# A change to a kernel

A Trainium2 kernel in raw Bass. Each change is traced through the code before it is run; then its result is given, and at the end why.

## The inputs

From the reference program:

~~~python
D_MODEL = 1024
BATCH = 1
SEQ = 128
DEPTH = 1
DEC_BATCH = 1
DEC_SEQ = 128
PAST_LEN = 128
GRID_W = 64
POOL_WIDTH = 512
POOL_GROUPS = 4
POOL_GROUP_DIM = POOL_WIDTH // POOL_GROUPS
POOL_WINDOWS = (2, 4, 8, 16)
RWKV_WIDTH = 512
RWKV_HEAD_SIZE = 64
RWKV_HEADS = RWKV_WIDTH // RWKV_HEAD_SIZE
DECAY_LORA = 64
AAA_LORA = 64
GATE_LORA = 128
N_EXPERTS = 32
TOP_K = 4
D_FF = 1024
SWIGLU_ALPHA = 1.702
SWIGLU_LIMIT = 7.0
RMS_EPS = 1e-6
GN_EPS = 1e-5 * RWKV_HEAD_SIZE
N_MOD = 6
OFF_R = POOL_WIDTH
OFF_MERGE = OFF_R + 3 * RWKV_WIDTH + 2 * DECAY_LORA + 2 * AAA_LORA + GATE_LORA
IN_COLS = OFF_MERGE + 2 * D_MODEL
SHIFT_COLS = OFF_MERGE - OFF_R
kernel_name = "pool_birwkv7_moe_prefix_dit"
~~~

The reference program's inputs, by name, type and shape:

~~~text
x_prompt: float32 [1, 128, 1024]
x_sample: float32 [1, 128, 1024]
state_fwd: float32 [1, 1, 8, 64, 64]
state_bwd: float32 [1, 1, 8, 64, 64]
c: float32 [1, 1024]
c_ctx: float32 [1024]
w_mod: float32 [1, 1024, 6144]
b_mod: float32 [1, 6144]
norm_mix_w: float32 [1, 1024]
w_in: float32 [1, 1024, 4480]
b_merge: float32 [1, 2048]
pool_w: float32 [1, 4, 128, 128]
pool_scale: float32 [1, 512]
w_pool_out: float32 [1, 512, 1024]
shift_mu: float32 [1, 1920]
decay_w0: float32 [1, 2, 512]
decay_w2: float32 [1, 2, 64, 512]
iclr_a0: float32 [1, 2, 512]
iclr_a2: float32 [1, 2, 64, 512]
gate_w2: float32 [1, 128, 512]
k_k: float32 [1, 512]
k_a: float32 [1, 512]
r_k: float32 [1, 8, 64]
ln_x_w: float32 [1, 512]
ln_x_b: float32 [1, 512]
w_rwkv_out: float32 [1, 512, 1024]
w_o: float32 [1, 1024, 1024]
norm_ffn_w: float32 [1, 1024]
router_w: float32 [1, 1024, 32]
router_b: float32 [1, 32]
expert_w_gu: float32 [1, 32, 1024, 2048]
expert_b_gu: float32 [1, 32, 2048]
expert_w_down: float32 [1, 32, 1024, 1024]
expert_b_down: float32 [1, 32, 1024]
norm_final_w: float32 [1024]
~~~

## The kernel

This version passes the check below. Parts that the changes do not touch are left out, as marked.

~~~python
import concourse.bass as bass
from concourse import mybir
from contextlib import ExitStack
F32 = mybir.dt.float32
I32 = mybir.dt.int32
U32 = mybir.dt.uint32
ALU = mybir.AluOpType
ACT = mybir.ActivationFunctionType
AX = mybir.AxisListType
P = 128
D = 1024
T = 128
NS = 2
TT = NS * T
KT = D // P
POOLW = 512
RW = 512
NT = RW // P
HS = 64
GRID_W = 64
RCOLS = 3 * RW + 3 * P
RTILES = RCOLS // P
OFF_M = POOLW + RCOLS
WINDOWS = (2, 4, 8, 16)
NE = 32
FF = 1024
SLOTS = 64
EXTRA = 16
ITEMS = NE + EXTRA + 1
DECAY = 0.6065306597126334
LIMIT = 7.0
ALPHA = 1.702
RMS_EPS = 1e-6
GN_EPS = 1e-5 * HS
RING = 12
FRING = 8
CW = 2048
GU_CHUNKS = KT
DN_CHUNKS = 4
def front_chunks():
    out = [("w_mod", 256 * i, 256) for i in range(8)]
    out += [("w_in", POOLW + 256 * i, 256) for i in range(RTILES // 2)] + [("w_in", OFF_M - P, P)]
    out += [("w_in", 0, 256), ("w_in", 256, 256)]
    out += [("w_mod", 2048 + 256 * i, 256) for i in range(16)]
    out += [("w_in", OFF_M + 256 * i, 256) for i in range(8)]
    out += [("w_pool_out", 512 * i, 512) for i in range(2)]
    out += [("w_rwkv_out", 512 * i, 512) for i in range(2)]
    out += [("w_o", 256 * i, 256) for i in range(4)]
    return out
MG = 4
MW = 256
CHUNKS = front_chunks()
NF = len(CHUNKS)
C_MODA, C_RWKV, C_POOL, C_MODB, C_MERGE, C_POUT, C_ROUT, C_WO = 0, 8, 16, 18, 34, 42, 44, 46
def released(c):
    if c < C_RWKV:
        return "moda_mm", c // MG + 1
    if c < C_POOL:
        return "proj_done", min(2 * (c - C_RWKV) + 2, RTILES)
    if c < C_MODB:
        return "pu_mm", c - C_POOL + 1
    if c < C_MERGE:
        return "modb_mm", (c - C_MODB) // MG + 1
    if c < C_POUT:
        return "merge_mm", 2 * (c - C_MERGE) + 2
    if c < C_ROUT:
        return "pout_mm", 4 * (c - C_POUT) + 4
    if c < C_WO:
        return "rout_mm", 4 * (c - C_ROUT) + 4
    return "wo_mm", 2 * (c - C_WO) + 2
def slot_of(c):
    return c % FRING if c < C_POUT else (6, 7, 0, 1, 4, 5, 2, 3)[c - C_POUT]
def freed(c):
    if c < C_POUT:
        return released(c - FRING)
    if c < C_WO:
        return released(C_MERGE + (c - C_POUT) + 4)
    return (("kq_mm", 4), ("kq_mm", 8), ("rout_used", KT), ("rout_used", KT))[c - C_WO]
USE = [sum(slot_of(b) == slot_of(c) for b in range(c + 1)) for c in range(NF)]
FRONT_USES = [sum(slot_of(c) == s for c in range(NF)) for s in range(RING)]
def trunk_kernel(nc, A, O, scratch):
    ctx = ExitStack()
    sems = {}
    def S(name):
        if name not in sems:
            sems[name] = ctx.enter_context(nc.semaphore(name))
        return sems[name]
    def sb(name, shape, dt=F32):
        return ctx.enter_context(nc.sbuf_tensor(name, shape, dt))
    ring = sb("ring", [P, RING, CW])
    ident = sb("ident", [P, P])
    ones = sb("ones", [P, P])
    upp = sb("upp", [P, P])
# ... lines 94 to 99 left out
    eidx = sb("eidx", [P, P])
# ... lines 101 to 108 left out
    cpad = sb("cpad", [P, KT, 32])
# ... lines 110 to 130 left out
    vt = sb("vt", [P, NS, RW])
# ... lines 132 to 168 left out
    W_M, W_X, W_AT, W_XT = 0, 1, 2, 3
    def kqm(g):
        return ring[:, 8 + g, 0:1024].rearrange("p (i k t) -> p i k t", i=4, k=2)
# ... lines 172 to 175 left out
    area = qr[:].rearrange("p d s c k t -> p (d s c k t)")
    merge = ring[:, 2:4, :].rearrange("p g (m t) -> p (g m) t", m=KT)
    x2t = bt[:].rearrange("p d s c t -> p (d s c t)").rearrange("p (s c) -> p s c", s=NS)
    xn2 = x2t
    ms = kt_[:].rearrange("p d s c t -> p (d s c t)").rearrange("p (m t) -> p m t", m=KT)
    gbc = pr[:, 0:8, :].rearrange("p m t -> p (m t)").rearrange("p (s c) -> p s c", s=NS)
    bgu = area[0:NE, 0:2048]
    bdn = area[0:NE, 2048:3072]
    rtw = sb("rtw", [P, KT, NE])
    rtb = sb("rtb", [NE, 1])
    wbuf = area[:, 3072:4096]
# ... lines 187 to 193 left out
    pwt = kk[:].rearrange("p c t -> p (c t)")[:, 512:768].rearrange("p (i t) -> p i t", i=NS)
    p2 = vt[:, 0, 0:256].rearrange("p (i s) -> p i s", i=NS)
    pw = vt[:, 0, 256:512].rearrange("p (i s) -> p i s", i=NS)
    sele = vt[0:NE, 1, 0:SLOTS]
    lg = sb("lg", [P, NS, NE])
    top8 = sb("top8", [P, NS, 8])
    idx8 = sb("idx8", [P, NS, 8], U32)
# ... lines 201 to 203 left out
    sel = sb("sel", [P, NS, NE])
# ... lines 205 to 208 left out
    gf = gate[:].rearrange("p c t -> p (c t)")
    oh4 = gf[:, 512:768].rearrange("p (s j e) -> p s j e", s=NS, j=4)
    cw4 = gf[:, 768:1024].rearrange("p (s j e) -> p s j e", s=NS, j=4)
    combT = vt[0:NE, 1, SLOTS:SLOTS + TT]
    cnt = sb("cnt", [NE, 8])
    fl = sb("fl", [NE, 3])
    posc = sb("posc", [NE, 3])
    oh16 = sb("oh16", [NE, 3, EXTRA])
    e16 = sb("e16", [NE, 2, EXTRA])
    item = sb("item", [1, ITEMS + 1], I32)
    base = sb("base", [P, ITEMS])
    fstat = sb("fstat", [P, 4])
    banks = [ctx.enter_context(nc.psum_tensor(f"bank{i}", [P, 512], F32)) for i in range(8)]
    def ring_in(c):
        _, _, n = CHUNKS[c]
        rt = min(KT, CW // n)
        return ring[:, slot_of(c), 0:rt * n].rearrange("p (k n) -> p k n", k=rt)
    def arrived(eng, c):
        eng.wait_ge(S(f"slot{slot_of(c)}_full"), 16 * USE[c])
    rwv = {n: A[n] for n in ("w_in", "w_mod", "w_pool_out", "w_rwkv_out", "w_o")}
    XB = [(0, 1), (2, 3)]
    PB = [banks[0], banks[5], banks[6], banks[7]]
    ZB = [0, 6, 1, 0]
    CB = [6, 2, 0]
    def unit_bank(u):
        return banks[5 + 2 * (u % 2)][:, 0:TT]
    FILL = [[("R", 0), ("R", 1), ("X", 0), ("X", 1)], [("R", 2)], [("R", 3), ("X", 2)], [("X", 3), ("M", 0), ("M", 1)],
            [("M", m) for m in range(2, 5)], [("M", m) for m in range(5, 7)], [("M", m) for m in range(7, 9)],
            [("M", m) for m in range(9, 16)]]
    AFTER = {n: i + 1 for names in (
        ("prmT", "xnT", "prbT", "pcnt", "pooled", "mixed", "gate", "norm", "vt", "s0", "inorm", "rk"),
        ("grow", "mean", "var", "istd", "xn2T", "logits", "lg", "x2", "rank", "combT", "pos", "list")) for i, n in enumerate(names)}
    IDENT, ZEROS, MASKS, LISTS = 1, 2, 3, 4
    NSTEP = 24
    BKSTEP = (7, 11)
    UNITS = [u for part in FILL for u in part]
    block = ctx.enter_context(nc.Block())
    @block.sync
    def _(sp):
        sp.dma_start(x[:, 0, :], A["x_prompt"][0]).then_inc(S("x_in"), 16)
        sp.dma_start(x[:, 1, :], A["x_sample"][0]).then_inc(S("x_in"), 16)
        def rows(dst, at, ap, n, s):
            sp.dma_start(dst[at:at + n, :], ap).then_inc(S(s), 16)
        def r128(ap):
            return ap.rearrange("(n p) -> n p", p=P)
# ... lines 254 to 257 left out
        rows(rows_a, 72, r128(A["norm_ffn_w"][0]), 8, "rows_a_in")
        rows(rows_a, 80, r128(A["b_merge"][0]), 16, "rows_a_in")
        def chunk(c):
            name, c0, n = CHUNKS[c]
            if c >= FRING:
                name_, count = freed(c)
                sp.wait_ge(S(name_), count)
            src = rwv[name][0].rearrange("(k p) n -> p k n", p=P)[:, :, c0:c0 + n]
            sp.dma_start(ring_in(c), src).then_inc(S(f"slot{slot_of(c)}_full"), 16)
        for c in range(8):
            chunk(c)
# ... lines 269 to 293 left out
        def expert_chunk(e, j):
            if j < GU_CHUNKS:
                src, dst = A["expert_w_gu"][0][bass.ds(e, 1), j * P:(j + 1) * P, :], ring[:, j, :]
                src = src.rearrange("o p n -> (o p) n")
            else:
                r = 2 * P * (j - GU_CHUNKS)
                src = A["expert_w_down"][0][bass.ds(e, 1), r:r + 2 * P, :].rearrange("o (i p) n -> p (o i) n", i=2)
                dst = ring[:, j, :].rearrange("p (i n) -> p i n", i=2)
            sp.dma_start(dst, src).then_inc(S(f"slot{j}_full"), 16)
# ... lines 303 to 320 left out
    def _(pool):
        g = nc.gpsimd
        n = [0]
        def step(ins):
            n[0] += 1
            ins.then_inc(S("pool_step"), 1)
            pool.wait_ge(S("pool_step"), n[0])
        def signal(ins, name, count):
            ins.then_inc(S(name), 1)
            pool.wait_ge(S(name), count)
        def keep(dst, src, pattern, op, fill, b=0, cm=1):
            step(g.affine_select(out=dst, in_=src, compare_op=op, fill=fill, base=b, pattern=pattern,
                                 channel_multiplier=cm))
        def build_spread(n):
            step(g.memset(spread, 0.0))
            signal(g.affine_select(out=spread.rearrange("p q (h c) -> p q h c", h=2), in_=spread.rearrange("p q (h c) -> p q h c", h=2),
                                   compare_op=ALU.not_equal, fill=1.0, base=0, pattern=[[-2, NT], [-1, 2], [0, HS]],
                                   channel_multiplier=1), "spread_ready", n)
# ... lines 339 to 392 left out
        pool.wait_ge(S("grow_ready"), 1)
        pool.dma_start(scratch.rearrange("g s (k p) -> (g s k) p", p=P), grow).then_inc(S("gates_out"), 16)
        pool.wait_ge(S("gates_out"), 16)
        for s in range(NS):
            for gr in range(4):
                n_ = 4 * s + gr
                pool.wait_ge(S("ma_ready"), n_ + 1)
                idb = ident[:].unsqueeze(1).to_broadcast([P, 4, P])
                signal(g.tensor_tensor(work[:, gr, W_X, :, :], idb, work[:, gr, W_M, :, :], ALU.subtract), "xa_ready", n_ + 1)
            if s == 1:
                pool.wait_ge(S("btm_ready"), 2)
                pool.wait_ge(S("bf_ready"), 2)
                build_spread(2)
        pool.wait_ge(S("y_mm"), 4)
        for gi in range(2):
            if gi:
                pool.wait_ge(S("wo_used"), 8)
            for s in range(NS):
                pool.dma_start(gbc[:, s, :], scratch[gi, s:s + 1, :].to_broadcast([P, D])).then_inc(S("gbc_in"), 16)
            if gi == 0:
                pool.dma_start(bgu, A["expert_b_gu"][0]).then_inc(S("bgu_in"), 16)
                pool.dma_start(bdn, A["expert_b_down"][0]).then_inc(S("bdn_in"), 16)
                pool.dma_start(wbuf, A["norm_final_w"].rearrange("(a n) -> a n", a=1).to_broadcast([P, D])).then_inc(S("wfin_in"), 16)
    @block.tensor
    def _(pe):
        mm = nc.tensor.matmul
        tr = nc.tensor.transpose
        pe.wait_ge(S("consts_ready"), IDENT)
        pe.wait_ge(S("rows_a_in"), 96)
        tr(banks[0][:, 0:96], rows_a[:], ident[0:96, 0:96]).then_inc(S("front_mm"), 1)
        for s in range(NS):
            pe.wait_ge(S("xn_ready"), s + 1)
            for k in range(KT):
                b = banks[1 + k // 2]
                last = tr(b[:, (k % 2) * TT + s * T:(k % 2) * TT + (s + 1) * T], xn[:, s, k * P:(k + 1) * P], ident[:])
        last.then_inc(S("front_mm"), 1)
        def mod_rows(c0, out, done):
            for j in range(MG):
                arrived(pe, c0 + j)
            for k in range(KT):
                for j in range(MG):
                    last = mm(out[32 * j:32 * (j + 1), :], cpad[:, k, :], ring_in(c0 + j)[:, k, :], start=(k == 0), stop=(k == KT - 1))
            last.then_inc(S(done), 1)
        def mod_turn(rows, out, done):
            for h in range(2):
                last = tr(out[:, h * P:(h + 1) * P], rows[:, h * P:(h + 1) * P], ident[:])
            last.then_inc(S(done), 1)
        pe.wait_ge(S("cpad_ready"), 1)
        for g in range(2):
            mod_rows(C_MODA + MG * g, unit_bank(g), "moda_mm")
        for g in range(2):
            pe.wait_ge(S("mrow_ready"), g + 1)
            mod_turn(mrow_a[:, g, :], banks[6][:, g * MW:(g + 1) * MW], "modat_mm")
        pe.wait_ge(S("rows_b_in"), 160)
        tr(banks[0][:, 128:183], rows_b[:], ident[0:55, 0:55]).then_inc(S("front_mm"), 1)
        fills = [0]
        def fill(part):
            for kind, i in FILL[part]:
                u = fills[0]
                if u >= 2:
                    pe.wait_ge(S("fill_used"), u - 1)
                if kind == "R":
                    mod_rows(C_MODB + MG * i, unit_bank(u), "modb_mm")
                elif kind == "X":
                    pe.wait_ge(S("fill_used"), UNITS.index(("R", i)) + 1)
                    mod_turn(mrow_b[:, i, :], unit_bank(u), "modbt_mm")
                else:
                    c = C_MERGE + i // 2
                    arrived(pe, c)
                    for k in range(KT):
                        last = mm(unit_bank(u), ring_in(c)[:, k, (i % 2) * P:(i % 2 + 1) * P], hnT[:, k, :],
                                  start=(k == 0), stop=(k == KT - 1))
                    last.then_inc(S("merge_mm"), 1)
                fills[0] += 1
# ... lines 467 to 519 left out
        MB = [banks[4], banks[2]]
# ... lines 521 to 571 left out
        def states_turn(j):
            for d in range(2):
                pe.wait_ge(S("bf_ready"), 2 * j + d + 1)
                if j:
                    pe.wait_ge(S("bk_ready"), d + 1)
                else:
                    pe.wait_ge(S("grow_ready"), 1)
                for q in range(NT):
                    last = tr(banks[6 + d][:, q * P:(q + 1) * P], bfin[:, d, q, :], ident[:])
                last.then_inc(S("bk_done"), 1)
        pe.wait_ge(S("gcol_ready"), 1)
        pe.wait_ge(S("cum_used"), 8)
        tr(banks[6][0:32, 0:P], gcol[:].rearrange("p g s k -> p (g s k)"), ident[:]).then_inc(S("late_mm"), 1)
        for s in range(NS):
            pe.wait_ge(S("btm_ready"), s + 1)
            pe.wait_ge(S("fill_used"), len(UNITS))
            def a(g):
                d, tp = g // 2, g % 2
                if g >= 2:
                    pe.wait_ge(S("a_evac"), 4 * s + g - 1)
                elif g == 0 and s == 1:
                    pe.wait_ge(S("y_evac"), 2)
                    pe.wait_ge(S("state_copied"), 1)
                ba, bat = banks[2 * (g % 2)], banks[2 * (g % 2) + 1]
                for i in range(4):
                    h, q = i // 2, 2 * tp + i % 2
                    mm(ba[:, i * T:(i + 1) * T], qr[:, d, s, q, 0, :], btm[s][:, d, q, h, :], start=True, stop=True)
                for i in range(4):
                    h, q = i // 2, 2 * tp + i % 2
                    last = mm(bat[:, i * T:(i + 1) * T], btm[s][:, d, q, h, :], qr[:, d, s, q, 0, :], start=True, stop=True)
                last.then_inc(S("a_mm"), 1)
            def m(k):
                g, n = k % 4, NSTEP * s + k
                if k < 4:
                    pe.wait_ge(S("a_evac"), 4 * s + g + 1)
                    pe.wait_ge(S("xa_ready"), 4 * s + g + 1)
                else:
                    pe.wait_ge(S("x_upd"), n - 4 + 1)
                if n >= 2:
                    pe.wait_ge(S("m_evac"), n - 1)
                for i in range(4):
                    last = mm(banks[4 + k % 2][:, i * T:(i + 1) * T], work[:, g, W_AT, i, :], work[:, g, W_X, i, :], start=True, stop=True)
                last.then_inc(S("m_mm"), 1)
            def x_(k):
                g, n = k % 4, NSTEP * s + k
                pe.wait_ge(S("m_evac"), n + 1)
                if k < 2:
                    pe.wait_ge(S("a_evac"), 4 * s + k + 3)
                else:
                    pe.wait_ge(S("x_upd"), n - 2 + 1)
                bx, bxt = XB[k % 2]
                for i in range(4):
                    if k < NSTEP - 4:
                        mm(banks[bx][:, i * T:(i + 1) * T], work[:, g, W_XT, i, :], work[:, g, W_M, i, :], start=True, stop=True)
                    last = mm(banks[bxt][:, i * T:(i + 1) * T], work[:, g, W_M, i, :], work[:, g, W_XT, i, :], start=True, stop=True)
                last.then_inc(S("x_mm"), 1)
            for unit, k in ((a, 0), (a, 1), (a, 2), (m, 0), (a, 3), (m, 1)):
                unit(k)
            for k in range(NSTEP):
                x_(k)
                if k + 2 < NSTEP:
# ... lines 633 to 664 left out
            def u(j):
                tp, d = j // 2, j % 2
                g, n = 2 * d + tp, 4 * s + j
                pe.wait_ge(S("z_evac"), n + 1)
                if n:
                    pe.wait_ge(S("u_evac"), n)
                if n and d == 0:
                    pe.wait_ge(S("y_evac"), n // 2)
                for i in range(4):
                    last = mm(banks[5][:, i * T:(i + 1) * T], work[:, g, W_XT, i, :], zs[:, d, i % 2, :, :].rearrange("p h v -> p (h v)"),
                              start=True, stop=True)
                last.then_inc(S("u_mm"), 1)
# ... lines 677 to 707 left out
        def branch(c0, src, done, tiles):
            for m in tiles:
                c = c0 + m // 4
                arrived(pe, c)
                if c0 == C_ROUT and m < 4:
                    pe.wait_ge(S("pout_used"), m + 5)
                elif m >= 4:
                    pe.wait_ge(S("rout_used" if c0 == C_ROUT else "pout_used"), m - 3)
                for k in range(4):
                    last = mm(banks[m % 4][:, 0:TT], ring_in(c)[:, k, (m % 4) * P:(m % 4 + 1) * P], src[:, k, :],
                              start=(k == 0), stop=(k == 3))
                last.then_inc(S(done), 1)
# ... lines 720 to 744 left out
        for s in range(NS):
            pe.wait_ge(S("xn2_ready"), s + 1)
            for k in range(KT):
                last = tr(banks[k // 2][:, (k % 2) * TT + s * T:(k % 2) * TT + (s + 1) * T], xn2[:, s, k * P:(k + 1) * P], ident[:])
        last.then_inc(S("late_mm"), 1)
        pe.wait_ge(S("hn2_ready"), 2)
        pe.wait_ge(S("router_in"), 32)
        for k in range(KT):
            last = mm(banks[5][0:NE, 0:TT], rtw[:, k, :], hnT[:, k, :], start=(k == 0), stop=(k == KT - 1))
        last.then_inc(S("late_mm"), 1)
        for s in range(NS):
            for k in range(KT):
                last = tr(banks[2 * s + k // 4][:, (k % 4) * P:(k % 4 + 1) * P], hnT[:, k, s * T:(s + 1) * T], ident[:])
            if s == 0:
                pe.wait_ge(S("lgT_ready"), 1)
                for st in range(NS):
                    lg_last = tr(banks[6][:, 256 + st * NE:256 + (st + 1) * NE], lgT[:, st * T:(st + 1) * T], ident[0:NE, 0:NE])
                lg_last.then_inc(S("late_mm"), 1)
        last.then_inc(S("late_mm"), 1)
        pe.wait_ge(S("sel_done"), 1)
        mm(banks[6][:, 0:2 * NE], upp[:], sel[:].rearrange("p s e -> p (s e)"), start=True, stop=True)
        mm(banks[6][:, NE:2 * NE], ones[:], sel[:, 0, :], start=False, stop=True, skip_group_check=True)
        for s in range(NS):
            last = mm(banks[6][0:NE, 64:65], sel[:, s, :], ones[:, 0:1], start=(s == 0), stop=(s == 1))
        last.then_inc(S("late_mm"), 1)
        pe.wait_ge(S("comb_ready"), 1)
        for s in range(NS):
            last = tr(banks[7][0:NE, s * T:(s + 1) * T], comb[:, s, :], ident[:])
        last.then_inc(S("late_mm"), 1)
        pe.wait_ge(S("extra_ready"), 1)
        mm(banks[5][0:NE, 65:66], upp[0:NE, 0:NE], cnt[:, 1:2], start=True, stop=True)
        mm(banks[5][:, 66:67], ones[0:NE, :], cnt[:, 1:2], start=True, stop=True).then_inc(S("late_mm"), 1)
        pe.wait_ge(S("e16_ready"), 1)
        mm(banks[5][:, 96:96 + EXTRA], eidx[0:NE, :], e16[:, 0, :], start=True, stop=True)
        mm(banks[5][:, 128:128 + EXTRA], ones[0:NE, :], e16[:, 1, :], start=True, stop=True).then_inc(S("late_mm"), 1)
        def gather():
            for k in range(KT):
                for s in range(NS):
                    last = mm(banks[6][:, k * SLOTS:(k + 1) * SLOTS], x2t[:, s, k * P:(k + 1) * P], p2[:, s, 0:SLOTS],
                              start=(s == 0), stop=(s == NS - 1))
            last.then_inc(S("gathered"), 1)
        pe.wait_ge(S("x2_ready"), 4)
        pe.wait_ge(S("sel_ready"), 1)
        gather()
        pe.wait_ge(S("combT_ready"), 1)
        pe.wait_ge(S("bdn_in"), 16)
        for s in range(NS):
            for h in range(2):
                mm(banks[2 * s + h][:, :], combT[:, s * T:(s + 1) * T], bdn[:, h * 512:(h + 1) * 512], start=True, stop=True)
        pe.wait_ge(S("items_ready"), 1)
        n_items = pe.value_load(item[0:1, ITEMS:ITEMS + 1], min_val=NE, max_val=NE + EXTRA)
        pe.wait_ge(S("bgu_in"), 16)
        with pe.Fori(0, n_items) as it:
            G, L = banks[4], banks[5]
            pe.wait_ge(S("xg_ready"), it + 1)
            pe.wait_ge(S("sele_ready"), it + 1)
            for h in range(2):
                r = slice(h * SLOTS, (h + 1) * SLOTS)
                mm(G[r, :], sele, bgu[:, h * 512:(h + 1) * 512], start=True, stop=False)
                mm(L[r, :], sele, bgu[:, FF + h * 512:FF + (h + 1) * 512], start=True, stop=False)
            for j in range(GU_CHUNKS):
                pe.wait_ge(S(f"slot{j}_full"), it * 16 + 16 * (FRONT_USES[j] + 1))
                for b, o in ((G, 0), (L, FF)):
                    for h in range(2):
                        last = mm(b[h * SLOTS:(h + 1) * SLOTS, :], xg[:, j, :], ring[:, j, o + h * 512:o + (h + 1) * 512],
                                  start=False, stop=(j == GU_CHUNKS - 1))
                last.then_inc(S("chunk_used"), 1)
            pe.wait_ge(S("sel_ready"), it + 2)
            gather()
            pe.wait_ge(S("pw_ready"), it + 1)
            for s in range(NS):
# ... lines 816 to 822 left out
            for j in range(DN_CHUNKS):
                pe.wait_ge(S(f"slot{GU_CHUNKS + j}_full"), it * 16 + 16 * (FRONT_USES[GU_CHUNKS + j] + 1))
                for i in range(2):
                    c = 2 * j + i
# ... lines 827 to 839 left out
    def _(act):
        af = nc.scalar.activation
# ... lines 842 to 847 left out
        act.wait_ge(S("prm_ready"), 1)
        af(csig[:].rearrange("p s k -> p (s k)"), prm[:, 0:16], ACT.Sigmoid).then_inc(S("csig_ready"), 1)
        for g in range(2):
            act.wait_ge(S("moda_mm"), g + 1)
            af(mrow_a[:, g, :], unit_bank(g), ACT.Copy).then_inc(S("mrow_ready"), 1)
        act.wait_ge(S("front_mm"), AFTER["xnT"])
        act.wait_ge(S("moda_ready"), 1)
# ... lines 855 to 860 left out
        for ct in range(RTILES):
            act.wait_ge(S("proj_done"), ct + 1)
            if ct >= 4:
                act.wait_ge(S("mix_done"), ct - 3)
            af(raw[:, ct % 4, :], PB[ct % 4][:, 0:TT], ACT.Copy).then_inc(S("raw_copied"), 1)
        fills = [0]
        def fill(part):
            for kind, i in FILL[part]:
                o = unit_bank(fills[0])
                if kind == "R":
                    act.wait_ge(S("modb_mm"), i + 1)
                    last = af(mrow_b[:, i, :], o, ACT.Copy)
                elif kind == "X":
                    act.wait_ge(S("modbt_mm"), i + 1)
                    last = af(modt[:, i, :, :].rearrange("p (j h) s -> p h j s", h=2),
                              o.rearrange("p (h j s) -> p h j s", h=2, j=MG)[:, :, :, 0:NS], ACT.Copy)
                else:
                    act.wait_ge(S("merge_mm"), max(i + 1, 2))
                    last = af(merge[:, i, :], o, ACT.Sigmoid, bias=prm[:, 80 + i:81 + i])
                last.then_inc(S("fill_used"), 1)
                fills[0] += 1
        fill(0)
        act.wait_ge(S("mix_done"), RTILES)
        af(pr[:, 12, :], pr[:, 12, :], ACT.Tanh)
        af(pr[:, 14, :], pr[:, 14, :], ACT.Sigmoid).then_inc(S("th_ready"), 1)
# ... lines 886 to 914 left out
        fill(6)
        def mask_heads(dst, src, s, name):
            for h in range(2):
                for d in range(2):
                    last = af(dst[:, d, :, h, :], src[:, d, s, :, :], ACT.Copy, scale=hm[:, h:h + 1])
            last.then_inc(S(name), 1)
        act.wait_ge(S("scan_ops_ready"), 1)
        mask_heads(btm[0], bt, 0, "btm_ready")
        mask_heads(ktm, kt_, 0, "ktm_ready")
        fill(7)
        act.wait_ge(S("scan_ops_ready"), 2)
        mask_heads(btm[1], bt, 1, "btm_ready")
        def own_unit_bank(ps, h):
            return ps[:, h * 2 * T:(h + 1) * 2 * T].rearrange("p (q c) -> p q c", q=2)[:, :, h * HS:(h + 1) * HS]
        def z_out(n):
            act.wait_ge(S("z_mm"), n + 1)
            if n >= 2:
                act.wait_ge(S("u_mm"), n - 1)
            for h in range(2):
                last = af(zs[:, n % 2, :, h, :], own_unit_bank(banks[4], h), ACT.Copy, scale=-1.0)
            last.then_inc(S("z_evac"), 1)
        def u_out(n):
            tp, d = (n // 2) % 2, n % 2
            act.wait_ge(S("u_mm"), n + 1)
            for h in range(2):
                last = af(us[:, 2 * d + tp, :, h, :], own_unit_bank(banks[5], h), ACT.Copy)
            last.then_inc(S("u_evac"), 1)
# ... lines 942 to 973 left out
        last.then_inc(S("hn2_ready"), 1)
        act.wait_ge(S("late_mm"), AFTER["logits"])
        af(lgT, banks[5][0:NE, 0:TT], ACT.Identity, bias=rtb[:, 0:1]).then_inc(S("lgT_ready"), 1)
        act.wait_ge(S("late_mm"), AFTER["x2"])
        af(x2t[:, 0, 0:512], banks[0][:, :], ACT.Copy).then_inc(S("x2_ready"), 1)
        act.wait_ge(S("top_ready"), 1)
        for s in range(NS):
            last = af(tw[:, s, :], top8[:, s, 0:4], ACT.Exp, bias=fstat[:, s:s + 1])
        last.then_inc(S("exp_ready"), 1)
        for j in range(1, 4):
            af(x2t[:, j // 2, (j % 2) * 512:(j % 2 + 1) * 512], banks[j][:, :], ACT.Copy).then_inc(S("x2_ready"), 1)
        act.wait_ge(S("late_mm"), AFTER["combT"])
        af(combT, banks[7][0:NE, 0:TT], ACT.Copy).then_inc(S("combT_ready"), 1)
        def gathered_out(n):
            act.wait_ge(S("gathered"), n)
            af(xg.rearrange("p k s -> p (k s)"), banks[6][:, :], ACT.Copy).then_inc(S("xg_ready"), 1)
        gathered_out(1)
        act.wait_ge(S("items_ready"), 1)
        n_items = act.value_load(item[0:1, ITEMS:ITEMS + 1], min_val=NE, max_val=NE + EXTRA)
        with act.Fori(0, n_items) as it:
# ... lines 994 to 996 left out
            act.wait_ge(S("pwt_done"), it + 1)
            af(pwt.rearrange("p s t -> p (s t)"), banks[7][:, 0:TT], ACT.Copy).then_inc(S("pwt_ready"), 1)
            act.wait_ge(S("chunk_used"), it * RING + RING)
            af(ysb, banks[4][:, :], ACT.Copy).then_inc(S("ysb_ready"), 1)
        for s in range(NS):
            act.wait_ge(S("res_ready"), s + 1)
# ... lines 1003 to 1009 left out
    def _(dve):
        v = nc.vector
        MUL, ADD, SUB = ALU.mult, ALU.add, ALU.subtract
        n = [0]
        def step(ins):
            n[0] += 1
            ins.then_inc(S("dve_step"), 1)
        def sync():
            dve.wait_ge(S("dve_step"), n[0])
        def own(ins):
            step(ins)
            sync()
        def last_of(name, count):
            dve.wait_ge(S(name), count)
        def bc(ap, m):
            return ap.unsqueeze(1).to_broadcast([P, m, ap.shape[-1]])
        def col(ap, m):
            return ap.unsqueeze(2).to_broadcast([P, ap.shape[-1], m])
# ... lines 1028 to 1084 left out
            def add(dst, src, j):
                return v.scalar_tensor_tensor(dst, src, mu[:, j, ct:ct + 1], dst, MUL, ADD)
# ... lines 1087 to 1175 left out
        v.tensor_copy(grow, banks[6][0:32, 0:P]).then_inc(S("grow_ready"), 1)
        def states_turn(j):
            src = (bt, kt_)[j]
            for d in range(2):
                if j:
                    dve.wait_ge(S("bk_done"), d + 1)
                v.tensor_tensor(bfin[:, d, :, :], src[:, d, 0, :, :], col(fin[:, d, :], T), MUL).then_inc(S("bf_ready"), 1)
            for d in range(2):
                dve.wait_ge(S("bk_done"), 2 * j + d + 1)
                v.tensor_copy(bkt[:, j, d, :], banks[6 + d][:, :]).then_inc(S("bk_ready"), 1)
        def b4(i):
            return banks[i][:].rearrange("p (i t) -> p i t", i=4)
# ... lines 1188 to 1197 left out
            def m_out(k):
                n = NSTEP * s + k
                dve.wait_ge(S("m_mm"), n + 1)
                v.tensor_tensor(work[:, k % 4, W_M, :, :], b4(4 + k % 2), bc(lvl[:, 1 + k // 4, (k % 4) // 2, :], 4), MUL).then_inc(S("m_evac"), 1)
            def x_out(k):
                g, n = k % 4, NSTEP * s + k
                dve.wait_ge(S("x_mm"), n + 1)
                if k >= 4:
                    last_of("x_upd", n - 4 + 1)
                bx, bxt = XB[k % 2]
                if k < NSTEP - 4:
                    step(v.tensor_tensor(work[:, g, W_X, :, :], work[:, g, W_X, :, :], b4(bx), SUB))
                v.tensor_tensor(work[:, g, W_XT, :, :], work[:, g, W_XT, :, :], b4(bxt), SUB).then_inc(S("x_upd"), 1)
# ... lines 1211 to 1220 left out
            def kq_out(j):
                tp, d = j // 2, j % 2
                g = 2 * d + tp
                dve.wait_ge(S("kq_mm"), 4 * s + j + 1)
                for i in range(2):
                    step(v.tensor_tensor(kqm(g)[:, 2 * i:2 * i + 2, :, :].rearrange("p i k t -> p i (k t)"),
                                         banks[2 * (j % 2) + i][:].rearrange("p (i c) -> p i c", i=2),
                                         bc(mqr[:, d, :, :].rearrange("p k t -> p (k t)"), 2), MUL))
                v.tensor_tensor(work[:, g, W_AT, :, :], b4(6 + j % 2), bc(mqr[:, d, 1, :], 4), MUL).then_inc(S("kq_evac"), 1)
            def y_out(tp):
                dve.wait_ge(S("y_mm"), 2 * s + tp + 1)
                v.tensor_tensor(kk[:, 2 * tp:2 * tp + 2, s * T:(s + 1) * T], banks[5][:, 0:2 * T].rearrange("p (q t) -> p q t", q=2),
                                corr[:, 2 * tp:2 * tp + 2, s * T:(s + 1) * T], ADD).then_inc(S("y_evac"), 1)
# ... lines 1234 to 1237 left out
        def pair(ap, j):
            return ap[:, 2 * j:2 * j + 2, :].rearrange("p c t -> p (c t)")
# ... lines 1240 to 1246 left out
        def merge_pool(m):
            dve.wait_ge(S("pout_mm"), m + 1)
            v.tensor_tensor(ms[:, m, :], merge[:, m, :], banks[m % 4][:, 0:TT], MUL).then_inc(S("pout_used"), 1)
# ... lines 1250 to 1278 left out
        for s in range(NS):
            v.tensor_scalar(xn2[:, s, :], x[:, s, :], stat[:, 4 + s:5 + s], None, MUL).then_inc(S("xn2_ready"), 1)
        dve.wait_ge(S("late_mm"), AFTER["xn2T"])
        last_of("gcol_ready", 1)
        for k in range(4, KT):
# ... lines 1284 to 1288 left out
        def choose(n, e):
            for s in range(NS):
                last = v.tensor_scalar(p2[:, s, :], iota2[:], base[:, bass.ds(n, 1)], rank[:, s, bass.ds(e, 1)], ADD, ALU.is_equal)
            last.then_inc(S("sel_ready"), 1)
        def expert_row(e):
            v.tensor_copy(sele, ident[0:NE, bass.ds(e, 1)].to_broadcast([NE, SLOTS])).then_inc(S("sele_ready"), 1)
        dve.wait_ge(S("late_mm"), AFTER["lg"])
        own(v.tensor_copy(lg[:].rearrange("p s e -> p (s e)"), banks[6][:, 256:256 + NS * NE]))
        for s in range(NS):
# ... lines 1298 to 1305 left out
        def over_choices(ap):
            return ap.unsqueeze(3).to_broadcast([P, NS, 4, NE])
        iot = iota2[:, 0:NE].unsqueeze(1).unsqueeze(1).to_broadcast([P, NS, 4, NE])
        own(v.tensor_tensor(oh4, iot, over_choices(idxf[:, :, 0:4]), ALU.is_equal))
        v.reduce_sum(sel[:], oh4.rearrange("p s j e -> p s e j"), axis=AX.X).then_inc(S("sel_done"), 1)
        dve.wait_ge(S("exp_ready"), 1)
        own(v.reduce_sum(fstat[:, 2:4], tw[:], axis=AX.X))
# ... lines 1313 to 1316 left out
        last_of("sel_done", 1)
        dve.wait_ge(S("late_mm"), AFTER["rank"])
        own(v.scalar_tensor_tensor(rank[:], banks[6][:, 0:2 * NE].rearrange("p (s e) -> p s e", s=NS), 1.0, sel[:], ADD, MUL))
        own(v.tensor_scalar(rank[:], rank[:], -1.0, None, ADD))
        choose(0, 0)
        expert_row(0)
        own(v.tensor_copy(cnt[:, 0:1], banks[6][0:NE, 64:65]))
        own(v.tensor_scalar(fl[:], thr3[0:NE, :], cnt[:, 0:1], None, ALU.is_lt))
        v.reduce_sum(cnt[:, 1:2], fl[:], axis=AX.X).then_inc(S("extra_ready"), 1)
        dve.wait_ge(S("late_mm"), AFTER["pos"])
        own(v.tensor_copy(cnt[:, 2:3], banks[5][0:NE, 65:66]))
        own(v.tensor_scalar(posc[:], iota3[0:NE, :], cnt[:, 2:3], None, ADD))
# ... lines 1329 to 1333 left out
        own(v.scalar_tensor_tensor(e16[:, 1, :], oh16[:, 2, :], 3.0, e16[:, 1, :], MUL, ADD))
        v.tensor_scalar(e16[:, 1, :], e16[:, 1, :], float(SLOTS), None, MUL).then_inc(S("e16_ready"), 1)
        dve.wait_ge(S("late_mm"), AFTER["list"])
        step(v.tensor_copy(item[0:1, NE:NE + EXTRA], banks[5][0:1, 96:96 + EXTRA]))
        step(v.tensor_copy(base[:, NE:NE + EXTRA], banks[5][:, 128:128 + EXTRA]))
        own(v.tensor_scalar(item[0:1, ITEMS:ITEMS + 1], banks[5][0:1, 66:67], float(NE), None, ADD))
        v.tensor_copy(tick[:], ones[:, 0:1]).then_inc(S("items_ready"), 1)
        dve.wait_ge(S("items_ready"), 1)
        n_items = dve.value_load(item[0:1, ITEMS:ITEMS + 1], min_val=NE, max_val=NE + EXTRA)
# ... lines 1343 to 1378 left out
_INS = ['x_prompt', 'x_sample', 'state_fwd', 'state_bwd', 'c', 'c_ctx', 'w_mod', 'b_mod', 'norm_mix_w', 'w_in', 'b_merge',
# ... lines 1380 to 1382 left out
_OUTS = [(1, 128, 1024), (1, 128, 1024), (1, 1, 8, 64, 64), (1, 1, 8, 64, 64)]
def kernel(**inputs):
# ... lines 1385 to 1388 left out
    arrays, A = {}, {}
    for name in _INS:
        a = np.ascontiguousarray(inputs[name])
        arrays[f"in_{name}"] = a
        A[name] = nc.dram_tensor(f"in_{name}", a.shape, mybir.dt.from_np(a.dtype), kind="ExternalInput").ap()
    outs = [nc.dram_tensor(f"out_{i}", s, F32, kind="ExternalOutput").ap() for i, s in enumerate(_OUTS)]
    scratch = nc.dram_tensor("gate_rows", (2, NS, D), F32, kind="Internal").ap()
# ... lines 1396 to 1400 left out
~~~

## The check

Each version is built for the chip and then run in the instruction-level simulator with its race detector on. The run must end, and the outputs must be finite and agree with the reference within bounds. A version can fail by a data race, a semaphore race, a deadlock, NaN or inf, wrong values, a read of memory that it has not written, or a refusal by the build. The simulator fills memory that was never written with NaN and refuses most reads of bytes that still belong to an earlier tile. The race detector takes semaphore waits and drains, with what follows from them, as order. Queue order serves between TensorE's matmuls and transposes, except in the row-tile case below; on another engine it does not order a compute instruction's write after an earlier compute instruction's read, whatever the distance. It also counts as data races, when nothing orders them, two engines on one PSUM bank and 32-partition quadrant, reads included; two matmuls from different row tiles of one tiling mode into one bank and quadrant; and two Pool instructions in which different Q7 cores both read or both write the same 16 partitions, the cores being counted from each operand's start partition. A wait on an engine's compute instruction covers its earlier compute instructions. Most reads of SBUF or PSUM bytes last written under another tensor's name are refused, padding included.

## Change 1, to the kernel above

~~~diff
--- before.py
+++ after.py
@@ -37,30 +37,31 @@
 CW = 2048
 GU_CHUNKS = KT
 DN_CHUNKS = 4
+MC = 4
+MG = 4
+MW = D // MG
 def front_chunks():
-    out = [("w_mod", 256 * i, 256) for i in range(8)]
-    out += [("w_in", POOLW + 256 * i, 256) for i in range(RTILES // 2)] + [("w_in", OFF_M - P, P)]
-    out += [("w_in", 0, 256), ("w_in", 256, 256)]
-    out += [("w_mod", 2048 + 256 * i, 256) for i in range(16)]
-    out += [("w_in", OFF_M + 256 * i, 256) for i in range(8)]
-    out += [("w_pool_out", 512 * i, 512) for i in range(2)]
-    out += [("w_rwkv_out", 512 * i, 512) for i in range(2)]
-    out += [("w_o", 256 * i, 256) for i in range(4)]
+    out = [("w_mod", D * g, D, 2 * r) for g in range(2) for r in range(MC)]
+    out += [("w_in", POOLW + 256 * i, 256, 0) for i in range(RTILES // 2)] + [("w_in", OFF_M - P, P, 0)]
+    out += [("w_in", 0, 256, 0), ("w_in", 256, 256, 0)]
+    out += [("w_mod", D * g, D, 2 * r) for g in range(2, 6) for r in range(MC)]
+    out += [("w_in", OFF_M + 256 * i, 256, 0) for i in range(8)]
+    out += [("w_pool_out", 512 * i, 512, 0) for i in range(2)]
+    out += [("w_rwkv_out", 512 * i, 512, 0) for i in range(2)]
+    out += [("w_o", 256 * i, 256, 0) for i in range(4)]
     return out
-MG = 4
-MW = 256
 CHUNKS = front_chunks()
 NF = len(CHUNKS)
 C_MODA, C_RWKV, C_POOL, C_MODB, C_MERGE, C_POUT, C_ROUT, C_WO = 0, 8, 16, 18, 34, 42, 44, 46
 def released(c):
     if c < C_RWKV:
-        return "moda_mm", c // MG + 1
+        return "moda_mm", c + 1
     if c < C_POOL:
         return "proj_done", min(2 * (c - C_RWKV) + 2, RTILES)
     if c < C_MODB:
         return "pu_mm", c - C_POOL + 1
     if c < C_MERGE:
-        return "modb_mm", (c - C_MODB) // MG + 1
+        return "modb_mm", c - C_MODB + 1
     if c < C_POUT:
         return "merge_mm", 2 * (c - C_MERGE) + 2
     if c < C_ROUT:
@@ -179,8 +180,8 @@
     xn2 = x2t
     ms = kt_[:].rearrange("p d s c t -> p (d s c t)").rearrange("p (m t) -> p m t", m=KT)
     gbc = pr[:, 0:8, :].rearrange("p m t -> p (m t)").rearrange("p (s c) -> p s c", s=NS)
-    bgu = area[0:NE, 0:2048]
-    bdn = area[0:NE, 2048:3072]
+    bgu = area[:, 0:2048]
+    bdn = area[:, 2048:3072]
     rtw = sb("rtw", [P, KT, NE])
     rtb = sb("rtb", [NE, 1])
     wbuf = area[:, 3072:4096]
@@ -194,7 +195,7 @@
     pwt = kk[:].rearrange("p c t -> p (c t)")[:, 512:768].rearrange("p (i t) -> p i t", i=NS)
     p2 = vt[:, 0, 0:256].rearrange("p (i s) -> p i s", i=NS)
     pw = vt[:, 0, 256:512].rearrange("p (i s) -> p i s", i=NS)
-    sele = vt[0:NE, 1, 0:SLOTS]
+    sele = vt[:, 1, 0:SLOTS]
     lg = sb("lg", [P, NS, NE])
     top8 = sb("top8", [P, NS, 8])
     idx8 = sb("idx8", [P, NS, 8], U32)
@@ -209,7 +210,7 @@
     gf = gate[:].rearrange("p c t -> p (c t)")
     oh4 = gf[:, 512:768].rearrange("p (s j e) -> p s j e", s=NS, j=4)
     cw4 = gf[:, 768:1024].rearrange("p (s j e) -> p s j e", s=NS, j=4)
-    combT = vt[0:NE, 1, SLOTS:SLOTS + TT]
+    combT = vt[:, 1, SLOTS:SLOTS + TT]
     cnt = sb("cnt", [NE, 8])
     fl = sb("fl", [NE, 3])
     posc = sb("posc", [NE, 3])
@@ -220,7 +221,7 @@
     fstat = sb("fstat", [P, 4])
     banks = [ctx.enter_context(nc.psum_tensor(f"bank{i}", [P, 512], F32)) for i in range(8)]
     def ring_in(c):
-        _, _, n = CHUNKS[c]
+        n = CHUNKS[c][2]
         rt = min(KT, CW // n)
         return ring[:, slot_of(c), 0:rt * n].rearrange("p (k n) -> p k n", k=rt)
     def arrived(eng, c):
@@ -231,10 +232,10 @@
     ZB = [0, 6, 1, 0]
     CB = [6, 2, 0]
     def unit_bank(u):
-        return banks[5 + 2 * (u % 2)][:, 0:TT]
+        return banks[6 + u % 2 if u >= len(UNITS) - 2 else 5 + 2 * (u % 2)][:, 0:TT]
     FILL = [[("R", 0), ("R", 1), ("X", 0), ("X", 1)], [("R", 2)], [("R", 3), ("X", 2)], [("X", 3), ("M", 0), ("M", 1)],
             [("M", m) for m in range(2, 5)], [("M", m) for m in range(5, 7)], [("M", m) for m in range(7, 9)],
-            [("M", m) for m in range(9, 16)]]
+            [("M", m) for m in range(9, 14)], [("M", 14)], [("M", 15)]]
     AFTER = {n: i + 1 for names in (
         ("prmT", "xnT", "prbT", "pcnt", "pooled", "mixed", "gate", "norm", "vt", "s0", "inorm", "rk"),
         ("grow", "mean", "var", "istd", "xn2T", "logits", "lg", "x2", "rank", "combT", "pos", "list")) for i, n in enumerate(names)}
@@ -258,11 +259,12 @@
         rows(rows_a, 72, r128(A["norm_ffn_w"][0]), 8, "rows_a_in")
         rows(rows_a, 80, r128(A["b_merge"][0]), 16, "rows_a_in")
         def chunk(c):
-            name, c0, n = CHUNKS[c]
+            name, c0, n, r0 = CHUNKS[c]
             if c >= FRING:
                 name_, count = freed(c)
                 sp.wait_ge(S(name_), count)
-            src = rwv[name][0].rearrange("(k p) n -> p k n", p=P)[:, :, c0:c0 + n]
+            src = rwv[name][0].rearrange("(k p) n -> p k n", p=P)
+            src = src[:, r0:min(r0 + CW // n, src.shape[1]), c0:c0 + n]
             sp.dma_start(ring_in(c), src).then_inc(S(f"slot{slot_of(c)}_full"), 16)
         for c in range(8):
             chunk(c)
@@ -410,8 +412,10 @@
             for s in range(NS):
                 pool.dma_start(gbc[:, s, :], scratch[gi, s:s + 1, :].to_broadcast([P, D])).then_inc(S("gbc_in"), 16)
             if gi == 0:
-                pool.dma_start(bgu, A["expert_b_gu"][0]).then_inc(S("bgu_in"), 16)
-                pool.dma_start(bdn, A["expert_b_down"][0]).then_inc(S("bdn_in"), 16)
+                step(g.memset(area[NE:2 * NE, 0:3072], 0.0))
+                step(g.memset(area[2 * NE:P, 0:3072], 0.0))
+                pool.dma_start(bgu[0:NE, :], A["expert_b_gu"][0]).then_inc(S("bgu_in"), 16)
+                pool.dma_start(bdn[0:NE, :], A["expert_b_down"][0]).then_inc(S("bdn_in"), 16)
                 pool.dma_start(wbuf, A["norm_final_w"].rearrange("(a n) -> a n", a=1).to_broadcast([P, D])).then_inc(S("wfin_in"), 16)
     @block.tensor
     def _(pe):
@@ -427,19 +431,21 @@
                 last = tr(b[:, (k % 2) * TT + s * T:(k % 2) * TT + (s + 1) * T], xn[:, s, k * P:(k + 1) * P], ident[:])
         last.then_inc(S("front_mm"), 1)
         def mod_rows(c0, out, done):
-            for j in range(MG):
-                arrived(pe, c0 + j)
-            for k in range(KT):
-                for j in range(MG):
-                    last = mm(out[32 * j:32 * (j + 1), :], cpad[:, k, :], ring_in(c0 + j)[:, k, :], start=(k == 0), stop=(k == KT - 1))
-            last.then_inc(S(done), 1)
+            for r in range(MC):
+                arrived(pe, c0 + r)
+                w = ring_in(c0 + r)
+                for k in range(2):
+                    for j in range(MG):
+                        last = mm(out[32 * j:32 * (j + 1), :], cpad[:, 2 * r + k, :], w[:, k, j * MW:(j + 1) * MW],
+                                  start=(r + k == 0), stop=(r == MC - 1 and k == 1))
+                last.then_inc(S(done), 1)
         def mod_turn(rows, out, done):
             for h in range(2):
                 last = tr(out[:, h * P:(h + 1) * P], rows[:, h * P:(h + 1) * P], ident[:])
             last.then_inc(S(done), 1)
         pe.wait_ge(S("cpad_ready"), 1)
         for g in range(2):
-            mod_rows(C_MODA + MG * g, unit_bank(g), "moda_mm")
+            mod_rows(C_MODA + MC * g, unit_bank(g), "moda_mm")
         for g in range(2):
             pe.wait_ge(S("mrow_ready"), g + 1)
             mod_turn(mrow_a[:, g, :], banks[6][:, g * MW:(g + 1) * MW], "modat_mm")
@@ -452,7 +458,7 @@
                 if u >= 2:
                     pe.wait_ge(S("fill_used"), u - 1)
                 if kind == "R":
-                    mod_rows(C_MODB + MG * i, unit_bank(u), "modb_mm")
+                    mod_rows(C_MODB + MC * i, unit_bank(u), "modb_mm")
                 elif kind == "X":
                     pe.wait_ge(S("fill_used"), UNITS.index(("R", i)) + 1)
                     mod_turn(mrow_b[:, i, :], unit_bank(u), "modbt_mm")
@@ -575,7 +581,7 @@
                 if j:
                     pe.wait_ge(S("bk_ready"), d + 1)
                 else:
-                    pe.wait_ge(S("grow_ready"), 1)
+                    pe.wait_ge(S("fill_used"), len(UNITS))
                 for q in range(NT):
                     last = tr(banks[6 + d][:, q * P:(q + 1) * P], bfin[:, d, q, :], ident[:])
                 last.then_inc(S("bk_done"), 1)
@@ -584,7 +590,7 @@
         tr(banks[6][0:32, 0:P], gcol[:].rearrange("p g s k -> p (g s k)"), ident[:]).then_inc(S("late_mm"), 1)
         for s in range(NS):
             pe.wait_ge(S("btm_ready"), s + 1)
-            pe.wait_ge(S("fill_used"), len(UNITS))
+            pe.wait_ge(S("fill_used"), len(UNITS) - 2 * (1 - s))
             def a(g):
                 d, tp = g // 2, g % 2
                 if g >= 2:
@@ -625,8 +631,12 @@
                         mm(banks[bx][:, i * T:(i + 1) * T], work[:, g, W_XT, i, :], work[:, g, W_M, i, :], start=True, stop=True)
                     last = mm(banks[bxt][:, i * T:(i + 1) * T], work[:, g, W_M, i, :], work[:, g, W_XT, i, :], start=True, stop=True)
                 last.then_inc(S("x_mm"), 1)
-            for unit, k in ((a, 0), (a, 1), (a, 2), (m, 0), (a, 3), (m, 1)):
-                unit(k)
+            for unit, k in ((a, 0), (a, 1), (fill, 8), (a, 2), (m, 0), (fill, 9), (a, 3), (m, 1)):
+                if unit != fill:
+                    unit(k)
+                elif s == 0:
+                    pe.wait_ge(S("grow_ready"), 1)
+                    fill(k)
             for k in range(NSTEP):
                 x_(k)
                 if k + 2 < NSTEP:
@@ -771,12 +781,6 @@
         for s in range(NS):
             last = tr(banks[7][0:NE, s * T:(s + 1) * T], comb[:, s, :], ident[:])
         last.then_inc(S("late_mm"), 1)
-        pe.wait_ge(S("extra_ready"), 1)
-        mm(banks[5][0:NE, 65:66], upp[0:NE, 0:NE], cnt[:, 1:2], start=True, stop=True)
-        mm(banks[5][:, 66:67], ones[0:NE, :], cnt[:, 1:2], start=True, stop=True).then_inc(S("late_mm"), 1)
-        pe.wait_ge(S("e16_ready"), 1)
-        mm(banks[5][:, 96:96 + EXTRA], eidx[0:NE, :], e16[:, 0, :], start=True, stop=True)
-        mm(banks[5][:, 128:128 + EXTRA], ones[0:NE, :], e16[:, 1, :], start=True, stop=True).then_inc(S("late_mm"), 1)
         def gather():
             for k in range(KT):
                 for s in range(NS):
@@ -786,11 +790,17 @@
         pe.wait_ge(S("x2_ready"), 4)
         pe.wait_ge(S("sel_ready"), 1)
         gather()
+        pe.wait_ge(S("extra_ready"), 1)
+        mm(banks[5][0:NE, 65:66], upp[0:NE, 0:NE], cnt[:, 1:2], start=True, stop=True)
+        mm(banks[5][:, 66:67], ones[0:NE, :], cnt[:, 1:2], start=True, stop=True).then_inc(S("late_mm"), 1)
         pe.wait_ge(S("combT_ready"), 1)
         pe.wait_ge(S("bdn_in"), 16)
         for s in range(NS):
             for h in range(2):
                 mm(banks[2 * s + h][:, :], combT[:, s * T:(s + 1) * T], bdn[:, h * 512:(h + 1) * 512], start=True, stop=True)
+        pe.wait_ge(S("e16_ready"), 1)
+        mm(banks[5][:, 96:96 + EXTRA], eidx[0:NE, :], e16[:, 0, :], start=True, stop=True)
+        mm(banks[5][:, 128:128 + EXTRA], ones[0:NE, :], e16[:, 1, :], start=True, stop=True).then_inc(S("late_mm"), 1)
         pe.wait_ge(S("items_ready"), 1)
         n_items = pe.value_load(item[0:1, ITEMS:ITEMS + 1], min_val=NE, max_val=NE + EXTRA)
         pe.wait_ge(S("bgu_in"), 16)
@@ -798,17 +808,17 @@
             G, L = banks[4], banks[5]
             pe.wait_ge(S("xg_ready"), it + 1)
             pe.wait_ge(S("sele_ready"), it + 1)
-            for h in range(2):
-                r = slice(h * SLOTS, (h + 1) * SLOTS)
-                mm(G[r, :], sele, bgu[:, h * 512:(h + 1) * 512], start=True, stop=False)
-                mm(L[r, :], sele, bgu[:, FF + h * 512:FF + (h + 1) * 512], start=True, stop=False)
             for j in range(GU_CHUNKS):
                 pe.wait_ge(S(f"slot{j}_full"), it * 16 + 16 * (FRONT_USES[j] + 1))
                 for b, o in ((G, 0), (L, FF)):
                     for h in range(2):
                         last = mm(b[h * SLOTS:(h + 1) * SLOTS, :], xg[:, j, :], ring[:, j, o + h * 512:o + (h + 1) * 512],
-                                  start=False, stop=(j == GU_CHUNKS - 1))
+                                  start=(j == 0), stop=(j == GU_CHUNKS - 1))
                 last.then_inc(S("chunk_used"), 1)
+                if j == 1:
+                    for b, o in ((G, 0), (L, FF)):
+                        for h in range(2):
+                            mm(b[h * SLOTS:(h + 1) * SLOTS, :], sele, bgu[:, o + h * 512:o + (h + 1) * 512], start=False, stop=False)
             pe.wait_ge(S("sel_ready"), it + 2)
             gather()
             pe.wait_ge(S("pw_ready"), it + 1)
@@ -848,7 +858,7 @@
         act.wait_ge(S("prm_ready"), 1)
         af(csig[:].rearrange("p s k -> p (s k)"), prm[:, 0:16], ACT.Sigmoid).then_inc(S("csig_ready"), 1)
         for g in range(2):
-            act.wait_ge(S("moda_mm"), g + 1)
+            act.wait_ge(S("moda_mm"), MC * (g + 1))
             af(mrow_a[:, g, :], unit_bank(g), ACT.Copy).then_inc(S("mrow_ready"), 1)
         act.wait_ge(S("front_mm"), AFTER["xnT"])
         act.wait_ge(S("moda_ready"), 1)
@@ -868,7 +878,7 @@
             for kind, i in FILL[part]:
                 o = unit_bank(fills[0])
                 if kind == "R":
-                    act.wait_ge(S("modb_mm"), i + 1)
+                    act.wait_ge(S("modb_mm"), MC * (i + 1))
                     last = af(mrow_b[:, i, :], o, ACT.Copy)
                 elif kind == "X":
                     act.wait_ge(S("modbt_mm"), i + 1)
@@ -921,7 +931,8 @@
         act.wait_ge(S("scan_ops_ready"), 1)
         mask_heads(btm[0], bt, 0, "btm_ready")
         mask_heads(ktm, kt_, 0, "ktm_ready")
-        fill(7)
+        for part in range(7, len(FILL)):
+            fill(part)
         act.wait_ge(S("scan_ops_ready"), 2)
         mask_heads(btm[1], bt, 1, "btm_ready")
         def own_unit_bank(ps, h):
@@ -983,7 +994,7 @@
         for j in range(1, 4):
             af(x2t[:, j // 2, (j % 2) * 512:(j % 2 + 1) * 512], banks[j][:, :], ACT.Copy).then_inc(S("x2_ready"), 1)
         act.wait_ge(S("late_mm"), AFTER["combT"])
-        af(combT, banks[7][0:NE, 0:TT], ACT.Copy).then_inc(S("combT_ready"), 1)
+        af(combT[0:NE, :], banks[7][0:NE, 0:TT], ACT.Copy).then_inc(S("combT_ready"), 1)
         def gathered_out(n):
             act.wait_ge(S("gathered"), n)
             af(xg.rearrange("p k s -> p (k s)"), banks[6][:, :], ACT.Copy).then_inc(S("xg_ready"), 1)
@@ -1291,7 +1302,7 @@
                 last = v.tensor_scalar(p2[:, s, :], iota2[:], base[:, bass.ds(n, 1)], rank[:, s, bass.ds(e, 1)], ADD, ALU.is_equal)
             last.then_inc(S("sel_ready"), 1)
         def expert_row(e):
-            v.tensor_copy(sele, ident[0:NE, bass.ds(e, 1)].to_broadcast([NE, SLOTS])).then_inc(S("sele_ready"), 1)
+            v.tensor_copy(sele, ident[:, bass.ds(e, 1)].to_broadcast([P, SLOTS])).then_inc(S("sele_ready"), 1)
         dve.wait_ge(S("late_mm"), AFTER["lg"])
         own(v.tensor_copy(lg[:].rearrange("p s e -> p (s e)"), banks[6][:, 256:256 + NS * NE]))
         for s in range(NS):
~~~

### Trace

1. The hunks, in order.
 - Chunk table: w_mod chunks become 2 row-blocks × 1024 columns. `released` counts one `moda_mm`/`modb_mm` per chunk.
 - `bgu`, `bdn`, `sele`, `combT` widen from 32 to 128 partitions (`area`, `vt`).
 - `ring_in`/`chunk`: fourth field r0.
 - `unit_bank`: the last two units use banks 6 and 7; `FILL` gets parts 8 and 9.
 - Pool: two memsets of `area` rows 32..127, columns 0:3072.
 - PE `mod_rows`: row-chunk order, with four increments per group.
 - `states_turn`: waits `fill_used` instead of `grow_ready`. The scan waits for 22 or 24 fills, and fills 8 and 9 sit between `a` units.
 - PE tail: "pos" moves after the first `gather()`, "list" after the down-bias matmuls.
 - Expert loop: bias matmuls move after chunk j=1.
 - ACT: waits ×MC, loop over parts 7..9, `combT[0:NE]`. DVE: `expert_row` on 128 rows.

2. Chunk table. Group g covers columns 1024g..1024g+1023; `w[:, k, j*MW:(j+1)*MW]` with MW=256 takes columns 1024g+256j, the columns of old chunk 4g+j. For r=0 the row blocks are 0,1; for r=3 they are 6,7, matching `cpad[:, 2 * r + k, :]`. `ring_in` gives 2048//1024=2 blocks. With n=128, min(0+16, 8)=8; with n=512, 4 of 4; with n=256, 8. Shapes agree on both DMA sides.

3. Does accumulation in `mod_rows` hold? `start=(r + k == 0)` fires once per j, and each j writes its own 32-partition quadrant. The Trainium skill's PSUM page states that a first matmul clears bits over the bank and the quadrants written, so the four groups are independent. The stop is at r=3, k=1. It closes.

4. Release counts: chunk 8 (slot 0) waits `moda_mm` 1, chunk 15 waits 8; PE increments 4 per group, 8 in all. For modb, chunk 18 releases at 1 and chunk 33 at 16; four groups give 16. ACT waits 4 and 8 for moda, 4(i+1) for modb. Any other waiter on these names is in left-out lines.

5. Units: 4 R + 4 X + 16 M = 24. u=22 (M14) goes to bank 6, u=23 (M15) to bank 7. Before fill(8), PE waits `grow_ready` 1, so DVE's read `v.tensor_copy(grow, banks[6][0:32, 0:P])` is finished. u=22 waits `fill_used` 21; u=23 waits 22, which includes u=21, the last user of bank 7. At s=0 the scan waits 22, so u=20, the last user of bank 5, is evacuated before `m(1)` writes bank 5. `states_turn(0)` waits 24 before writing banks 6 and 7, and 24 lies behind the `grow_ready` wait. ACT runs parts 7..9 before its next waits, and PE fills 8 and 9 do not depend on `btm[1]`, so no cycle appears.

6. Are the widened operands written? The Pool memsets cover rows 32..63 and 64..127 of `area`, and `step` waits for each. The `bgu`/`bdn` DMAs are issued afterwards, so PE's `bdn_in` and `bgu_in` waits cover the zeros. They run after `y_mm` 4, where the older DMAs already overwrote rows 0..31 of these columns. Rows 32..127 of `combT` hold old `vt` values under the same tensor; multiplied by zero rows of `bdn` they add 0 if finite. `sele` takes `ident[:, e]` with e<32, which is zero in rows 32..127. The two memsets touch disjoint partitions and are ordered by `step`.

7. Expert loop: j=0 starts each half of G and L and later matmuls add. The bias falls after j=1 and before j=2, so the `chunk_used` increment of j=7 covers it. The wait that guards the next write of `sele` is left out.

8. PE tail, old order: combT transposes, then `extra_ready`, pos, `e16_ready`, list, `x2_ready` 4, `sel_ready` 1, `gather()`. New order: combT transposes, `x2_ready` 4, `sel_ready` 1, `gather()`, and only then `extra_ready`. `late_mm` still rises as combT, pos, list, so the `AFTER` numbers hold.

9. Which order did the moved `extra_ready` wait supply? `gather` writes `banks[6][:, k * SLOTS:(k + 1) * SLOTS]` for k=0..7: columns 0..511, all 128 partitions. Printed DVE lines, in order: read rank from `banks[6][:, 0:2 * NE]`, adjust it, `choose(0, 0)` which increments `sel_ready` to 1, `expert_row(0)`, then `own(v.tensor_copy(cnt[:, 0:1], banks[6][0:NE, 64:65]))`, then `fl`, then `extra_ready`. The `cnt` read of bank 6 comes after the `sel_ready` increment and before `extra_ready`. PE now passes with `sel_ready` 1 only.

10. Could another wait before `gather` cover that read? `x2_ready` 4 comes from ACT, which waits `late_mm` and `top_ready`; then it increments for j=1..3. The top-8 precedes ranking, so it lies before the `cnt` copy. `comb_ready` has its increment in a left-out line. In the passing version PE waited `comb_ready` before the pos matmuls, and DVE waits `AFTER["pos"]` right after `extra_ready`, so `comb_ready` cannot come after that wait. The printed DVE run from `last_of("sel_done", 1)` to `extra_ready` contains no `comb_ready` increment, so on DVE it precedes the rank read. Neither wait covers the copy.

11. Consequence: a PE write of bank 6, quadrant 0, column 64 (k=1) is unordered with DVE's read of that word. Even at other columns the same bank and quadrant counts as a conflict; the Trainium skill's PSUM page reports a collision when TensorE writes while VectorE reads one bank × quadrant. If gather went first, `cnt` would also hold a gathered activation instead of a token count.

12. Remaining: pos and list use bank 5, and DVE reads of it are fenced by `late_mm` and `e16_ready`. No deadlock, since `extra_ready` needs nothing from `gather`.

13. Weighing: the mod rewrite, fills and widened operands show no fault on printed lines. The moved `extra_ready` wait leaves `gather` unordered with the `cnt` read of bank 6 on every schedule, by absence of any covering wait. Wrong counts would follow only on some timings. The forecast is a data race on bank 6.

Verdict before the run: it fails with a data race (chance of passing: 4 in 100).

### Result

The version failed with a data race.

~~~text
PsumBankConflict: PSUM bank conflict (core 0): PE WRITE(bank6) and the earlier DVE READ(bank6) both use PSUM bank 6, partitions 0-31, and nothing orders them: the earlier instruction is DVE instruction #510 and engine PE is only synchronized with DVE instructions through #508.
Prior Instruction I-3986 : DVE TensorCopy out=[dt.float32@cnt_set:[[8, 32], [1, 1]]] in=[dt.float32@bank6_set+64:[[512, 32], [1, 1]]]  update:S[dve_step]++1
Current Instruction I-2600 :  PE Matmult wait:S[sel_ready]>=1 out=[dt.float32@bank6_set:[[512, 128], [1, 64]]] in=[dt.float32@vt_set:[[1024, 128], [1, 64]], dt.float32@bt_set:[[2048, 128], [1, 128]]] start_tensor_calc=True stop_tensor_calc=False tile_size=(128, 128) tile_position=(0, 0) 
~~~

## Trying a fix

Step 9 found this: DVE instruction #510 is the `cnt` copy from `bank6`, while `sel_ready` orders PE only through #508, the second instruction of `choose(0, 0)`. The copy must precede that increment. Moving it on DVE keeps `gather()` ahead of `extra_ready`.

~~~diff
--- before.py
+++ after.py
@@ -1330,7 +1330,7 @@
         own(v.scalar_tensor_tensor(rank[:], banks[6][:, 0:2 * NE].rearrange("p (s e) -> p s e", s=NS), 1.0, sel[:], ADD, MUL))
         own(v.tensor_scalar(rank[:], rank[:], -1.0, None, ADD))
+        own(v.tensor_copy(cnt[:, 0:1], banks[6][0:NE, 64:65]))
         choose(0, 0)
         expert_row(0)
-        own(v.tensor_copy(cnt[:, 0:1], banks[6][0:NE, 64:65]))
         own(v.tensor_scalar(fl[:], thr3[0:NE, :], cnt[:, 0:1], None, ALU.is_lt))
         v.reduce_sum(cnt[:, 1:2], fl[:], axis=AX.X).then_inc(S("extra_ready"), 1)
~~~

PE's wait for `sel_ready` 1 now covers both DVE reads of bank 6, rank and `cnt`, before `gather()` overwrites it. Each semaphore keeps its count, and the copy needs only the matmuls behind `AFTER["rank"]`, so no deadlock is added. The remaining risk is a hidden fault: the left-out wait before the next write of `sele` may not cover the bias matmuls moved behind chunk j=1. A pass is still the likelier result. Chance of passing: 84 in 100.

The patched version passed the check.

The run confirms that the bank 6 order was the only failure the check found; the patched version was not run on a chip. The patch cures the fault and keeps `gather()` early, but `choose(0, 0)` now follows the `cnt` copy. "The copy must precede that increment" is too strong: a PE wait on `extra_ready` before `gather()` also orders them, but takes back that move. "Both DVE reads" omits the earlier `lg` read.

## Why change 1 failed

What decides is the bank and quadrant, not the column: the check counts unordered accesses by two engines to one PSUM bank and 32-partition quadrant as a race, and the Trainium skill's PSUM page reports a collision when such accesses overlap in time. Before the change `gather()` followed `pe.wait_ge(S("extra_ready"), 1)`, which covered the `cnt` copy. On a chip an overlap can give wrong data, and a late copy could take a gathered value as a token count.

The trace in hindsight. The forecast was right. Step 9 decided it, and step 10 ruled out `x2_ready` and `comb_ready` as cover; for `comb_ready` it reasoned around left-out lines, and the message bears it out. Step 11 began with column 64, k=1; the message names the k=0 write, the same-bank case that the step also gave. Step 7 rested on left-out lines for the `sele` guard, and step 6 left "if finite" open for old `vt` rows; the patched version keeps both and passes in the simulator.

To carry over. When a PE block is moved ahead of a semaphore wait, list every access by another engine that the wait covered in the PSUM banks and quadrants the block writes, reads and writes alike and other columns included, and check that the remaining waits still order the block after each.
